# A change to a kernel

A Trainium2 kernel in raw Bass. Each change is traced through the code before it is run; then its result is given, and at the end why.

## The inputs

From the reference program:

~~~python
D_MODEL = 1024
BATCH = 1
SEQ = 512
DEPTH = 1
HEAD_DIM = 64
ATTN_WIDTH = D_MODEL // 2
ATTN_HEADS = ATTN_WIDTH // HEAD_DIM
MOBA_BLOCK = 256
MOBA_TOPK = 3
Q_CHUNK = 64
POOL_WIDTH = D_MODEL // 4
POOL_WINDOWS = (2, 4, 8, 16)
POOL_GROUPS = len(POOL_WINDOWS)
POOL_GROUP_DIM = POOL_WIDTH // POOL_GROUPS
CONV_WIDTH = D_MODEL // 4
CONV_KERNEL = 31
N_BRANCHES = 3
D_FF = -(-8 * D_MODEL // (3 * 256)) * 256
REL_BUCKETS = 32
REL_MAX_DIST = 128
EPS = 1e-6
NEG = -1e30
IN_WIDTH = 3 * ATTN_WIDTH + POOL_WIDTH + 2 * CONV_WIDTH + N_BRANCHES * D_MODEL
IN_SPLITS = [ATTN_WIDTH, 2 * ATTN_WIDTH, 3 * ATTN_WIDTH,
             3 * ATTN_WIDTH + POOL_WIDTH,
             3 * ATTN_WIDTH + POOL_WIDTH + 2 * CONV_WIDTH]
kernel_name = "hybrid_gated_moba_pool_conv_block"
_drawn_inputs = setup_inputs
def setup_inputs(seed: int = 0) -> dict:
    key = jax.random.key(seed)
    ks = jax.random.split(key, 20)
    def nrm(k, shape, s):
        return jax.random.normal(k, shape, jnp.float32) * s
    gd = POOL_GROUP_DIM
    return {
        "x": nrm(ks[0], (BATCH, SEQ, D_MODEL), 1.0),
        "pre_mix_g": 1.0 + nrm(ks[1], (DEPTH, D_MODEL), 0.1),
        "w_in": nrm(ks[2], (DEPTH, D_MODEL, IN_WIDTH), D_MODEL ** -0.5),
        "b_gate": nrm(ks[3], (DEPTH, N_BRANCHES * D_MODEL), 0.1),
        "w_attn_o": nrm(ks[4], (DEPTH, ATTN_WIDTH, D_MODEL), ATTN_WIDTH ** -0.5),
        "rel_bias": nrm(ks[5], (REL_BUCKETS, ATTN_HEADS), 0.5),
        "w_pool_g": nrm(ks[6], (DEPTH, POOL_GROUPS, gd, gd), gd ** -0.5),
        "pool_scale": 1.0 + nrm(ks[7], (DEPTH, POOL_WIDTH), 0.1),
        "w_pool_o": nrm(ks[8], (DEPTH, POOL_WIDTH, D_MODEL), POOL_WIDTH ** -0.5),
        "w_dw": nrm(ks[9], (DEPTH, CONV_KERNEL, CONV_WIDTH), CONV_KERNEL ** -0.5),
        "b_dw": nrm(ks[10], (DEPTH, CONV_WIDTH), 0.02),
        "conv_ln_g": 1.0 + nrm(ks[11], (DEPTH, CONV_WIDTH), 0.1),
        "conv_ln_b": nrm(ks[12], (DEPTH, CONV_WIDTH), 0.02),
        "w_conv_o": nrm(ks[13], (DEPTH, CONV_WIDTH, D_MODEL), CONV_WIDTH ** -0.5),
        "w_out": nrm(ks[14], (DEPTH, D_MODEL, D_MODEL), D_MODEL ** -0.5),
        "post_mix_g": 1.0 + nrm(ks[15], (DEPTH, D_MODEL), 0.1),
        "pre_ffn_g": 1.0 + nrm(ks[16], (DEPTH, D_MODEL), 0.1),
        "w_ffn_in": nrm(ks[17], (DEPTH, D_MODEL, 2 * D_FF), D_MODEL ** -0.5),
        "w_ffn_out": nrm(ks[18], (DEPTH, D_FF, D_MODEL), D_FF ** -0.5),
        "post_ffn_g": 1.0 + nrm(ks[19], (DEPTH, D_MODEL), 0.1),
    }
def setup_inputs(seed=0):
    import zlib
    import numpy as np
    out = dict(_drawn_inputs(seed))
    spreads = {}
    factors = {'b_dw': 2.787, 'conv_ln_b': 6.365}
    for name, (base, spread) in spreads.items():
        noise = np.random.default_rng([zlib.crc32(name.encode()), seed]).standard_normal(out[name].shape)
        drawn = base * np.exp(spread * noise) if base else spread * noise
        out[name] = __import__('jax').numpy.asarray(drawn.astype(out[name].dtype))
    for name, factor in factors.items():
        out[name] = (out[name] * factor).astype(out[name].dtype)
    return out
~~~

## The kernel

This version passes the check below. Parts that the changes do not touch are left out, as marked.

~~~python
import math
from contextlib import ExitStack
import numpy as np
import concourse.bass as bass
from concourse import mybir
F32 = mybir.dt.float32
F32R = mybir.dt.float32r
BF16 = mybir.dt.bfloat16
ALU = mybir.AluOpType
ACT = mybir.ActivationFunctionType
P = 128
SEQ = 512
D_MODEL = 1024
DFF = 2816
TOK = SEQ // P
KT = D_MODEL // P
PAIRS = 4
HEAD = 64
ATT = 512
GATES = 3 * KT
COL_Q, COL_K, COL_V, COL_POOL = 0, ATT, 2 * ATT, 3 * ATT
COL_CONV = COL_POOL + 256
COL_GATE = COL_CONV + 512
CONV_K = 31
CONV_PAD = 32
POOL_PAD = 16
EPS = 1e-6
# ... lines 28 to 35 stand in the diff
FF_PLAIN = 2
U_DOWN = U_FF + 2 * FF_PLAIN
FF_PAIRS = FF_TILES - FF_PLAIN
FF_HALF = FF_TILES // 2
RING = 3
TOK_HALF = SEQ // 2
# ... lines 42 to 65 left out
    return sum(len(down_loads(m)) for m in range(n + 1))
# ... lines 67 to 73 left out
V_PRE, V_GATE, V_PSCALE, V_BDW, V_LNG, V_LNB, V_DW = 0, 8, 32, 34, 36, 38, 40
V_LEN = 40 + 2 * CONV_K
# ... lines 76 to 81 stand in the diff
          rel_bias, w_pool_g, pool_const, out):
    comb = nc.dram_tensor("comb", (4, FF_HALF * P, SEQ), F32, kind="Internal").ap()
    bias_scratch = nc.dram_tensor("bias_scratch", (2 * PAIRS, BIAS_LEN), F32, kind="Internal").ap()
    base = 16512
    def at(name, kb, shape, dtype=F32):
        return nc.alloc_sbuf_tensor_at(name, [P] + shape, dtype, offset=base + int(kb * 1024))
    raw = at("raw", 0, [RING, 1024])
    w_hi = at("w_hi", 12, [RING, 1024], F32R)
    w_lo = at("w_lo", 24, [RING, 1024], F32R)
    h_hi = at("h_hi", 36, [KT, SEQ], F32R)
    h_lo = at("h_lo", 52, [KT, SEQ], F32R)
    gate = at("gate", 68, [GATES, SEQ])
# ... lines 94 to 96 left out
    bias_vec = at("bias_vec", 72, [BIAS_LEN])
    junk_x = at("junk_x", 76, [D_MODEL + 8], BF16)
# ... lines 99 to 105 stand in the diff
    x_tok = at("x_tok", 162, [TOK, D_MODEL + 8])
# ... lines 107 to 113 stand in the diff
    pT_lo = at("pT_lo", 170, [TOK, SEQ], F32R)
    neg_logit = at("neg_logit", 178, [2, SEQ])
    prob = at("prob", 182, [2, SEQ])
    bias_h = at("bias_h", 186, [2, SEQ])
    t1 = at("t1", 190, [2, SEQ], F32R)
    t2 = at("t2", 194, [2, SEQ], F32R)
    t3 = at("t3", 198, [2, SEQ])
# ... lines 121 to 153 left out
    ident = at("ident", 202, [P])
    mean_w = at("mean_w", 202.5, [P], F32R)
    pool_w = at("pool_w", 203, [2, P])
    pool_w_hi = at("pool_w_hi", 204, [2, P], F32R)
    pool_w_lo = at("pool_w_lo", 205, [2, P], F32R)
    vec = at("vec", 206, [V_LEN])
    const = at("const", 206.5, [C_LEN])
    half_bias = at("half_bias", 206.75, [GATES])
    half_dw = at("half_dw", 207, [2 * CONV_K])
# ... lines 163 to 167 left out
    with ExitStack() as ctx:
        bank = [ctx.enter_context(nc.psum_tensor(f"bank{i}", [P, SEQ], F32)) for i in range(8)]
        def sem(name):
            return ctx.enter_context(nc.semaphore(name))
# ... lines 172 to 176 left out
        bias_stored, bias_full, out_stored = sem("bias_stored"), sem("bias_full"), sem("out_stored")
        hi_done, lo_done, unit_done = sem("hi_done"), sem("lo_done"), sem("unit_done")
        ident_done, prep_done, pads_done, pool_w_split = (
            sem("ident_done"), sem("prep_done"), sem("pads_done"), sem("pool_w_split"))
        bias_filled, bias_spread = sem("bias_filled"), sem("bias_spread")
        sq_done, pool_tick, rstd_done, xn_done, xt_done = (
            sem("sq_done"), sem("pool_tick"), sem("rstd_done"), sem("xn_done"), sem("xt_done"))
        h_hi_done, h_lo_done = sem("h_hi_done"), sem("h_lo_done")
        const_full, low_rest_done, eps_put = sem("const_full"), sem("low_rest_done"), sem("eps_put")
        acc_act, acc_dve, qk_hi, k_zeroed = sem("acc_act"), sem("acc_dve"), sem("qk_hi"), sem("k_zeroed")
        s_full, s_read, exp_done, inv_done, p_ready = (
# ... lines 188 to 193 stand in the diff
            sem("br_split"), sem("br_mm"), sem("br_act"), sem("br_ready"))
        sums_done, sums_scaled = sem("sums_done"), sem("sums_scaled")
        mix_read, mix_part, mix_sum, m_hi, m_lo = sem("mix_read"), sem("mix_part"), sem("mix_sum"), sem("m_hi"), sem("m_lo")
        d0_full, d1_full, yg_done, x1_done, h2_hi, h2_lo, xt2_done = (
            sem("d0_full"), sem("d1_full"), sem("yg_done"), sem("x1_done"), sem("h2_hi"), sem("h2_lo"),
# ... lines 199 to 214 left out
        comb_k = [comb[i].rearrange("(k p) n -> p k n", p=P) for i in range(4)]
        def whole(tile):
# ... lines 217 to 227 stand in the diff
                if not (isinstance(u, int) and u < RING):
                    sp.wait_ge(lo_done, u - RING + 1)
                sp.dma_start(view(raw[:, slot, :]), src).then_inc(raw_full[slot], 16)
            for t in range(TOK):
                sp.dma_start(x_tok[:, t, 0:D_MODEL], x[0, t * P:(t + 1) * P, :]).then_inc(x_full[t], 16)
            first = [COL_CONV + 256, COL_CONV, COL_CONV + 384, COL_CONV + 128, COL_POOL, COL_POOL + 128]
            sp.dma_start(vec[:, :], vecs).then_inc(vec_full, 16)
            sp.wait_ge(x_full[1], 16)
            for u, col in enumerate(first):
# ... lines 237 to 239 left out
                if u == RING + 1:
                    sp.wait_ge(bias_spread, 32)
                    sp.dma_start(bias_scratch, bias_vec[0:8, :]).then_inc(bias_stored, 16)
                if u == 2:
                    sp.dma_start(table[0:8, :], rel_bias).then_inc(tab_full, 16)
                    sp.dma_start(const[:, :], pool_const).then_inc(const_full, 16)
                    sp.wait_ge(prep_done, 1)
# ... lines 247 to 262 stand in the diff
                load(u, u % RING, w_branch[m], whole)
                if m == 3:
                    sp.wait_ge(vo_read, 12)
                    sp.dma_start(x1[:, 0:2, :], x_tiles[:, 0:2, :]).then_inc(x1_full[0], 16)
# ... lines 267 to 454 left out
        def _(act):
            def hi(u, slot):
                act.wait_ge(raw_full[slot], _raw_count(u, slot))
                if not (isinstance(u, int) and u < RING):
                    act.wait_ge(unit_done, in_ring(u) - RING + 1 if isinstance(u, int) else u)
                act.activation(w_hi[:, ring_slot(u, slot), :], raw[:, slot, :], ACT.Copy).then_inc(hi_done, 1)
            def ring_slot(u, slot):
                return in_ring(u) % RING
            def hi_at(u, slot, hslot, loads, done):
                act.wait_ge(raw_full[slot], loads)
                act.wait_ge(unit_done, done)
                act.activation(w_hi[:, hslot, :], raw[:, slot, :], ACT.Copy).then_inc(hi_done, 1)
# ... lines 467 to 488 left out
            for u in range(FIRST_UNITS):
                hi(u + 2, (u + 2) % RING)
                if u in (0, 2):
                    act.wait_ge(unit_done, u + 1)
                    act.activation(conv_gate[:, u // 2, :], bank[u % RING][:, :], ACT.Tanh, scale=0.5).then_inc(acc_act, 1)
# ... lines 494 to 499 stand in the diff
                if i >= 2:
                    act.wait_ge(t_full, 8 * p + i - 1)
                act.activation(prob[:, i % 2, 0:w], neg_logit[:, i % 2, 0:w], ACT.Exp, bias=neg_max[:, i:i + 1],
                               scale=-1.0, accum_out=row_sum[:, i:i + 1]).then_inc(exp_done, 1)
            def pT_hi_part(p, i):
# ... lines 505 to 577 stand in the diff
                    act.wait_ge(d_done, 2)
                    act.activation(t1[:, :, :], conv_acc[:, :, :], ACT.Copy).then_inc(ln_act, 1)
                if j == 1:
                    act.wait_ge(ln_dve, 2)
                    act.activation(t3[:, :, :], conv_acc[:, :, :], ACT.Square).then_inc(ln_act, 1)
                    act.wait_ge(ln_act, 2)
                    act.activation(t1[:, :, :], t3[:, :, :], ACT.Copy).then_inc(ln_act, 1)
                if j == 7:
                    act.wait_ge(ln_dve, 7)
                    for c in range(2):
                        act.activation(conv_acc[:, c, :], conv_acc[:, c, :], ACT.Identity,
                                       scale=vec[:, V_LNG + c:V_LNG + c + 1],
                                       bias=vec[:, V_LNB + c:V_LNB + c + 1]).then_inc(ln_act, 1)
                    act.wait_ge(ln_act, 6)
                    act.activation(t3[:, :, :], conv_acc[:, :, :], ACT.Tanh, scale=0.5).then_inc(ln_act, 1)
                if j == 6:
                    act.activation(t1[:, :, :], d_pool[:, :, :], ACT.Copy).then_inc(ln_act, 1)
                if j == 8:
                    for c in range(2):
                        act.wait_ge(br_mm, c + 1)
                        act.activation(br_hi[:, 4 + c, :], bank[5 + c][:, :], ACT.Copy,
# ... lines 599 to 607 stand in the diff
            def wo_hi_part(n):
# ... lines 609 to 611 left out
                act.activation(wo_hi[half][:, 2 * kp:2 * kp + 2, :], k2(raw[:, u % RING, :]), ACT.Copy).then_inc(hi_done, 1)
            def hi_int(u):
                hi_at(u, u % RING, in_ring(u) % RING, 16 * (u // RING + 1), in_ring(u) - RING + 1)
            for m in range(KT):
                u = U_MIX + m
# ... lines 617 to 623 stand in the diff
                    wo_hi_part(3)
# ... lines 625 to 813 left out
        def _(dve):
# ... lines 815 to 817 left out
            def lo_at(slot, hslot, count):
                lo(w_lo[:, hslot, :], slot, (raw[:, slot, :], w_hi[:, hslot, :].bitcast(F32)), count)
            def lo_int(u):
                lo_at(u % RING, in_ring(u) % RING, u + 1)
# ... lines 822 to 850 left out
            for u in range(FIRST_UNITS):
                lo_int(u + 2)
                if u in (1, 3):
# ... lines 854 to 856 left out
                    dve.scalar_tensor_tensor(out=u_conv[:, c, CONV_PAD:], in0=conv_gate[:, c, :], scalar=1.0,
                                             in1=bank[u % RING][:, :], op0=ALU.add, op1=ALU.mult).then_inc(acc_dve, 1)
                if u == 4:
                    dve.wait_ge(acc_dve, 2)
                    dve.wait_ge(prep_done, 4)
                    for c in range(2):
# ... lines 863 to 877 stand in the diff
                if i == 0:
                    dve.wait_ge(bias_full, 16 * p + 16)
                if i >= 2:
                    dve.wait_ge(exp_done, 8 * p + i - 1)
                dve.wait_ge(s_full, 8 * p + i + 1)
                dve.memset(spare[:, i:i + 1], 0.0)
                dve.tensor_tensor_reduce(neg_logit[:, i % 2, 0:w], bank[3 + i % 2][:, 0:w],
                                         bias_h[:, head, w - 1::-1], -0.125, 3e38, ALU.add, ALU.min,
                                         neg_max[:, i:i + 1]).then_inc(s_read, 1)
            def normalise(p, g):
                dve.wait_ge(exp_done, 8 * p + 2 * g + 2)
                dve.reciprocal(row_inv[:, 2 * g:2 * g + 2], row_sum[:, 2 * g:2 * g + 2]).then_inc(inv_done, 1)
                dve.wait_ge(inv_done, 4 * p + g + 1)
                for i in (2 * g, 2 * g + 1):
                    w = (i % 4 + 1) * P
                    dve.tensor_scalar(prob[:, i % 2, 0:w], prob[:, i % 2, 0:w], row_inv[:, i:i + 1], None, ALU.mult)\
                       .then_inc(p_ready, 1)
            def pT_lo_part(p, i):
                qt = i % 4
                dve.wait_ge(t_hi, 8 * p + i + 1)
                dve.tensor_tensor(pT_lo[:, 0:qt + 1, qt * P:(qt + 1) * P],
                                  bank[5 + i % 2][:, 0:(qt + 1) * P].rearrange("p (k c) -> p k c", c=P),
                                  pT_hi[:, 0:qt + 1, qt * P:(qt + 1) * P].bitcast(F32), ALU.subtract).then_inc(t_read, 1)
# ... lines 901 to 908 stand in the diff
                dve.wait_ge(o_moved, 2 * p + 1 + head)
                rows = HEAD_ROWS[head]
                dve.tensor_tensor(o_sum[rows, :], bank[7][rows, :], o_sum[rows, :], ALU.add).then_inc(o_summed, 1)
            def o_lo_part(p, head):
                dve.wait_ge(vo_hi, 3 * p + 2 + head)
                rows = HEAD_ROWS[head]
                dve.tensor_tensor(br_lo[rows, p, :], o_sum[rows, :], br_hi[rows, p, :].bitcast(F32), ALU.subtract)\
                   .then_inc(vo_read, 1)
            def pool_diff(part):
                lo_row, s_ = ((0, sum_a), (64, sum_b))[part]
                rows = slice(lo_row, lo_row + 64)
# ... lines 920 to 922 left out
                dve.tensor_tensor(s_[rows, :, POOL_PAD:POOL_PAD + 16], s_[rows, :, POOL_PAD:POOL_PAD + 16],
                                  ratio[rows, :, :], ALU.mult).then_inc(sums_scaled, 1)
                dve.wait_ge(sums_scaled, part + 1)
                for c in range(2):
                    ins = dve.scalar_tensor_tensor(out=d_pool[rows, c, :], in0=s_[rows, c, POOL_PAD:],
# ... lines 928 to 976 stand in the diff
                            if j == 0:
# ... lines 978 to 984 stand in the diff
            def branch_steps(j):
                if j == 0:
                    dve.wait_ge(ln_act, 1)
                    dve.tensor_tensor(t2[:, :, :], conv_acc[:, :, :], t1[:, :, :].bitcast(F32), ALU.subtract)\
# ... lines 989 to 1020 left out
                if j == 8:
                    for c in range(2):
                        dve.wait_ge(br_act, 1 + c)
                        dve.scalar_tensor_tensor(out=br_lo[:, 4 + c, :], in0=bank[5 + c][:, :],
                                                 scalar=vec[:, V_PSCALE + c:V_PSCALE + c + 1],
                                                 in1=br_hi[:, 4 + c, :].bitcast(F32), op0=ALU.mult,
                                                 op1=ALU.subtract).then_inc(br_ready, 1)
                    dve.wait_ge(br_act, 3)
                    dve.wait_ge(ln_dve, 9)
# ... lines 1030 to 1039 stand in the diff
                   .then_inc(m_lo, 1)
            for m in range(KT):
                u = U_MIX + m
# ... lines 1043 to 1302 left out
        def _(pe):
            def mm3(dst, a_hi, a_lo, b_hi, b_lo, start, stop, resumed=False):
                pe.matmul(dst, a_hi, b_hi, start=start, stop=False, skip_group_check=resumed)
                pe.matmul(dst, a_hi, b_lo, start=False, stop=False, skip_group_check=resumed)
                return pe.matmul(dst, a_lo, b_hi, start=False, stop=stop, skip_group_check=resumed)
            def unit(slot, dst, m_hi_, m_lo_, before_k=None, cols=slice(0, SEQ)):
                for k in range(KT):
                    if before_k:
                        before_k(k)
                    ins = mm3(dst[:, cols], w_hi[:, slot, k * P:(k + 1) * P], w_lo[:, slot, k * P:(k + 1) * P],
                              m_hi_[:, k, cols], m_lo_[:, k, cols], k == 0, k == KT - 1)
                return ins
# ... lines 1315 to 1356 left out
            def scores(p, i):
                head, qt = divmod(i, 4)
                w = (qt + 1) * P
                q = slice(qt * P, qt * P + P)
                if i >= 2:
                    pe.wait_ge(s_read, 8 * p + i - 1)
                pe.matmul(bank[3 + i % 2][:, 0:w], q_parts[:, head, q], k_hi2[:, head, 0:w], start=True, stop=False)
                pe.matmul(bank[3 + i % 2][:, 0:w], q_parts[:, head, q], k_lo2[:, head, 0:w], start=False, stop=True)\
                  .then_inc(s_full, 1)
            def turn_probs(p, i):
                qt = i % 4
                pe.wait_ge(p_ready, 8 * p + i + 1)
                if i >= 2:
                    pe.wait_ge(t_read, 8 * p + i - 1)
                for kb in range(qt + 1):
# ... lines 1372 to 1382 stand in the diff
                for kb in range(TOK):
                    q = slice(kb * P, SEQ)
                    pe.matmul(bank[7][:, q], v_parts[:, head, kb, :], pT_hi[:, kb, q], start=kb == 0, stop=False)
# ... lines 1386 to 1470 stand in the diff
                if m == 0:
# ... lines 1472 to 1478 stand in the diff
                    if m == 0 and i:
                        pe.wait_ge(br_ready, 1 + i)
                    for k in ks:
                        ins = mm3(bank[MIX_BANK[m % 2] + i][:, :], w_hi[:, u % RING, k * P:(k + 1) * P],
# ... lines 1483 to 1485 left out
            def out_tile(half, t, ks):
                dst = bank[(D0, D1)[half][t]]
                for k in ks:
# ... lines 1489 to 1492 left out
                    ts = slice(t * P, (t + 1) * P)
# ... lines 1494 to 1610 left out
            for t in range(2):
                for n in range(DOWN_UNITS - RING, DOWN_UNITS):
# ... lines 1613 to 1615 left out
                    for i, (ph, k) in enumerate(down_steps(n)):
                        ins = down(n, i, ph, k, t)
                ins.then_inc(y1_full, 1)
# ... lines 1619 to 1624 stand in the diff
    near = [n if n < 16 else min(31, 16 + int(math.log(n / 16) / math.log(8) * 16)) for n in range(BIAS_LEN - P + 1)]
    return [(b, near.index(b), len(near) - near[::-1].index(b)) for b in range(32)]
def pooling_constants():
    c = np.zeros((P, C_LEN), np.float32)
    for tile in range(2):
        for half in range(2):
            w = (2, 4, 8, 16)[2 * tile + half]
            rows = slice(64 * half, 64 * half + 64)
# ... lines 1633 to 1635 left out
def kernel(**inputs):
# ... lines 1637 to 1641 left out
    def columns(v):
        return v.reshape(-1, P).T
    vecs = _np.concatenate(
        [columns(a["pre_mix_g"][0]), columns(a["b_gate"][0]), columns(a["pool_scale"][0]), columns(a["b_dw"][0]),
         columns(a["conv_ln_g"][0]), columns(a["conv_ln_b"][0]), a["w_dw"][0].T[:P], a["w_dw"][0].T[P:]], axis=1)
# ... lines 1647 to 1654 stand in the diff
             ("pool_const", pooling_constants())]
    nc = _bacc.Bacc("TRN2", target_bir_lowering=False, num_devices=1)
    arrays, args = {}, []
    for name, value in feeds:
# ... lines 1659 to 1666 left out
~~~

## The check

Each version is built for the chip and then run in the instruction-level simulator with its race detector on. The run must end, and the outputs must be finite and agree with the reference within bounds. A version can fail by a data race, a semaphore race, a deadlock, NaN or inf, wrong values, a read of memory that it has not written, or a refusal by the build. The simulator fills memory that was never written with NaN and refuses most reads of bytes that still belong to an earlier tile.

## Change 1, to the kernel above

~~~diff
--- before.py
+++ after.py
@@ -28,8 +28,10 @@
 BIAS_LEN = 640
 MASKED = -1e30
 FIRST_UNITS = 6
-PAIR_UNITS = 9
-U_MIX = FIRST_UNITS + PAIRS * PAIR_UNITS
+V_UNITS = 4
+PAIR_GATES = (5, 6, 6, 7)
+PAIR_STEPS = 9
+U_MIX = FIRST_UNITS + V_UNITS + 2 * PAIRS + sum(PAIR_GATES)
 U_OUT = U_MIX + KT
 U_FF = U_OUT + 8
 FF_TILES = DFF // P
@@ -76,6 +78,14 @@
 C_RATIO, C_INV = 0, 32
 C_LEN = 34
 HEAD_ROWS = (slice(0, HEAD), slice(HEAD, P))
+def pair_size(p):
+    return 2 + PAIR_GATES[p]
+def pair_first(p):
+    return FIRST_UNITS + V_UNITS + sum(pair_size(m) for m in range(p))
+def first_gate(p):
+    return sum(PAIR_GATES[:p])
+def unit_bank(u):
+    return (u if u < FIRST_UNITS else u - V_UNITS) % RING
 def in_ring(u):
     return u if u < U_OUT else u - 8
 def build(nc, x, w_in, w_branch, w_out, w_ffn_in, w_ffn_out, vecs, post_mix_g, pre_ffn_g, post_ffn_g,
@@ -99,7 +109,7 @@
     conv_gate = at("conv_gate", 96, [2, SEQ])
     u_pool = at("u_pool", 190, [2, POOL_PAD + SEQ])
     sum_a = at("sum_a", 194.25, [2, POOL_PAD + SEQ])
-    sum_b = at("sum_b", 104, [2, POOL_PAD + SEQ])
+    sum_b = at("sum_b", 118, [2, POOL_PAD + SEQ])
     u_conv = at("u_conv", 124, [2, CONV_PAD + SEQ])
     d_pool = at("d_pool", 140, [2, SEQ])
     conv_acc = at("conv_acc", 144, [2, SEQ])
@@ -107,7 +117,7 @@
     q_parts = at("q_parts", 148, [2, SEQ], F32R)
     k_hi2 = at("k_hi2", 152, [2, SEQ], F32R)
     k_lo2 = at("k_lo2", 112, [2, SEQ], F32R)
-    vT = at("vT", 156, [SEQ])
+    v_store = at("v_store", 100, [PAIRS, TOK, P])
     o_sum = at("o_sum", 156, [SEQ])
     v_parts = at("v_parts", 158, [2, TOK, P], F32R)
     pT_hi = at("pT_hi", 162, [TOK, SEQ], F32R)
@@ -188,6 +198,7 @@
             sem("s_full"), sem("s_read"), sem("exp_done"), sem("inv_done"), sem("p_ready"))
         t_full, t_hi, t_read = sem("t_full"), sem("t_hi"), sem("t_read")
         vo_full, vo_hi, vo_read = sem("vo_full"), sem("vo_hi"), sem("vo_read")
+        v_full, v_kept = sem("v_full"), sem("v_kept")
         o_moved, o_summed = sem("o_moved"), sem("o_summed")
         conv_step, ln_act, ln_dve, ln_mm, ln_rstd, d_done, br_split, br_mm, br_act, br_ready = (
             sem("conv_step"), sem("ln_act"), sem("ln_dve"), sem("ln_mm"), sem("ln_rstd"), sem("d_done"),
@@ -217,11 +228,15 @@
             return tile
         def k2(tile):
             return tile.rearrange("p (k c) -> p k c", k=2)
+        FIRST_FREED = [(acc_act, 1), (acc_dve, 1), (acc_act, 2), (acc_dve, 2), (acc_act, 3), (acc_act, 4)]
         def pair_unit_freed(p, j):
+            if j < 0 and p == 0:
+                return FIRST_FREED[j]
+            if j < 0:
+                return pair_unit_freed(p - 1, pair_size(p - 1) + j)
             if j < 2:
                 return acc_dve, 2 + 2 * p + j + 1
-            return acc_act, 4 + 7 * p + (j - 2) + 1
-        FIRST_FREED = [(acc_act, 1), (acc_dve, 1), (acc_act, 2), (acc_dve, 2), (acc_act, 3), (acc_act, 4)]
+            return acc_act, 4 + first_gate(p) + (j - 2) + 1
         @block.sync
         def _(sp):
             def load(u, slot, src, view):
@@ -247,16 +262,21 @@
                     for g in range(4):
                         r0, c = (g % 2) * 64, g // 2
                         sp.dma_start(pool_w[r0:r0 + 64, c, r0:r0 + 64], w_pool_g[0, g]).then_inc(pool_w_full, 16)
+            for n in range(V_UNITS):
+                u = FIRST_UNITS + n
+                load(u, u % RING, w_in[COL_V // P + n], whole)
             def pair_loads(p):
-                for j in range(PAIR_UNITS):
-                    tile = [COL_Q, COL_K, COL_V][j] // P + p if j < 3 else COL_GATE // P + 6 * p + (j - 3)
-                    load(FIRST_UNITS + PAIR_UNITS * p + j, j % RING,
-                         w_in[bass.ds(tile, 1), :, :].rearrange("a p c -> p (a c)"), whole)
-                    if j == 3:
+                for j in range(pair_size(p)):
+                    tile = [COL_Q, COL_K][j] // P + p if j < 2 else COL_GATE // P + first_gate(p) + (j - 2)
+                    u = pair_first(p) + j
+                    load(u, u % RING, w_in[tile], whole)
+                    if j == 4:
+                        if p:
+                            sp.wait_ge(s_read, 8 * p)
                         src = bass.AP(bias_scratch.tensor, p * (2 * BIAS_LEN), [[1, P], [BIAS_LEN, 2], [1, SEQ]])
                         sp.dma_start(bias_h[:, :, :], src).then_inc(bias_full, 16)
             sp.wait_ge(bias_stored, 16)
-            with sp.Fori(0, PAIRS) as p:
+            for p in range(PAIRS):
                 pair_loads(p)
             for m in range(KT):
                 u = U_MIX + m
@@ -494,6 +514,16 @@
                 if u >= 4:
                     act.wait_ge(unit_done, u + 1)
                     act.activation(u_pool[:, u - 4, POOL_PAD:], bank[u % RING][:, :], ACT.Copy).then_inc(acc_act, 1)
+            for n in range(V_UNITS):
+                hi(FIRST_UNITS + n + 2, (FIRST_UNITS + n + 2) % RING)
+            for t in range(TOK):
+                if t < TOK - 1:
+                    act.wait_ge(v_full, t + 1)
+                else:
+                    act.wait_ge(unit_done, FIRST_UNITS + V_UNITS)
+                act.activation(v_store[:, :, t, :], bank[V_BANK + t][:, :].rearrange("p (a c) -> p a c", c=P), ACT.Copy)\
+                   .then_inc(v_kept, 1)
+            act.wait_ge(v_kept, TOK)
             def exp(p, i):
                 w = (i % 4 + 1) * P
                 act.wait_ge(s_read, 8 * p + i + 1)
@@ -505,73 +535,80 @@
                 qt = i % 4
                 act.wait_ge(t_full, 8 * p + i + 1)
                 if i >= 4:
-                    act.wait_ge(vo_full, 3 * p + 2)
+                    act.wait_ge(vo_full, 2 * p + 1)
                 act.activation(pT_hi[:, 0:qt + 1, qt * P:(qt + 1) * P],
                                bank[5 + i % 2][:, 0:(qt + 1) * P].rearrange("p (k c) -> p k c", c=P),
                                ACT.Copy).then_inc(t_hi, 1)
             def v_hi_part(p):
-                act.wait_ge(vo_full, 3 * p + 1)
+                if p:
+                    act.wait_ge(vo_full, 2 * p)
                 for head, cols in enumerate(HEAD_ROWS):
-                    ins = act.activation(v_parts[:, head, :, cols],
-                                         bank[7][:, :].rearrange("p (k c) -> p k c", c=P)[:, :, cols], ACT.Copy)
+                    ins = act.activation(v_parts[:, head, :, cols], v_store[:, p, :, cols], ACT.Copy)
                 ins.then_inc(vo_hi, 1)
             def o_other_part(p, head):
-                act.wait_ge(vo_full, 3 * p + 2 + head)
+                act.wait_ge(vo_full, 2 * p + 1 + head)
+                if p:
+                    act.wait_ge(vo_read, 3 * (p - 1) + 2 + head)
                 act.activation(o_sum[HEAD_ROWS[head], :], bank[7][HEAD_ROWS[1 - head], :], ACT.Copy).then_inc(o_moved, 1)
             def o_hi_part(p, head):
                 act.wait_ge(o_summed, 2 * p + 1 + head)
                 rows = HEAD_ROWS[head]
                 act.activation(br_hi[rows, p, :], o_sum[rows, :], ACT.Copy).then_inc(vo_hi, 1)
-            def pair_steps(p, last):
-                for j in range(PAIR_UNITS):
-                    u = FIRST_UNITS + PAIR_UNITS * p + j
-                    hi_at(u + 2, (j + 2) % RING, (j + 2) % RING, 16 * (3 * p + 3 + (j + 2) // 3), u)
-                    if j == 3:
-                        exp(p, 0)
-                        exp(p, 1)
-                    if j == 4:
-                        v_hi_part(p)
-                        pT_hi_part(p, 0)
-                        pT_hi_part(p, 1)
-                        exp(p, 2)
-                        exp(p, 3)
-                    if j == 5:
-                        pT_hi_part(p, 2)
-                        pT_hi_part(p, 3)
-                        exp(p, 4)
-                        exp(p, 5)
-                    if j == 6:
-                        o_other_part(p, 0)
-                        pT_hi_part(p, 4)
-                        pT_hi_part(p, 5)
-                        o_hi_part(p, 0)
-                        exp(p, 6)
-                        exp(p, 7)
-                    if j == 7:
-                        pT_hi_part(p, 6)
-                        pT_hi_part(p, 7)
-                    if j == 8:
-                        o_other_part(p, 1)
-                        o_hi_part(p, 1)
-                    if last:
+            def attention_step(p, s):
+                if s == 2:
+                    v_hi_part(p)
+                if s == 3:
+                    exp(p, 0)
+                    exp(p, 1)
+                if s == 4:
+                    pT_hi_part(p, 0)
+                    pT_hi_part(p, 1)
+                    exp(p, 2)
+                    exp(p, 3)
+                if s == 5:
+                    pT_hi_part(p, 2)
+                    pT_hi_part(p, 3)
+                    exp(p, 4)
+                    exp(p, 5)
+                if s == 6:
+                    o_other_part(p, 0)
+                    pT_hi_part(p, 4)
+                    pT_hi_part(p, 5)
+                    o_hi_part(p, 0)
+                    exp(p, 6)
+                    exp(p, 7)
+                if s == 7:
+                    pT_hi_part(p, 6)
+                    pT_hi_part(p, 7)
+                if s == 8:
+                    o_other_part(p, 1)
+                    o_hi_part(p, 1)
+            def pair_steps(p):
+                for j in range(pair_size(p)):
+                    u = pair_first(p) + j
+                    src = bank[unit_bank(u)]
+                    hi(u + 2, (u + 2) % RING)
+                    if p and pair_size(p - 1) + j < PAIR_STEPS:
+                        attention_step(p - 1, pair_size(p - 1) + j)
+                    attention_step(p, j)
+                    if p == PAIRS - 1:
                         branch_steps(j)
                     act.wait_ge(unit_done, u + 1)
                     if j == 0:
                         for head, rows in enumerate(HEAD_ROWS):
-                            ins = act.activation(q_parts[rows, head, :], bank[j % RING][rows, :], ACT.Copy)
+                            ins = act.activation(q_parts[rows, head, :], src[rows, :], ACT.Copy)
                         ins.then_inc(qk_hi, 1)
                     elif j == 1:
                         for head, rows in enumerate(HEAD_ROWS):
                             for to in HEAD_ROWS:
-                                ins = act.activation(k_hi2[to, head, :], bank[j % RING][rows, :], ACT.Copy)
+                                ins = act.activation(k_hi2[to, head, :], src[rows, :], ACT.Copy)
                         ins.then_inc(qk_hi, 1)
-                    elif j == 2:
-                        act.wait_ge(acc_dve, 2 * p + 3)
-                        act.activation(vT[:, :], bank[j % RING][:, :], ACT.Copy).then_inc(acc_act, 1)
                     else:
-                        g = 6 * p + (j - 3)
-                        act.activation(gate[:, g, :], bank[j % RING][:, :], ACT.Tanh, scale=0.5,
-                                       bias=half_bias[:, bass.ds(g, 1)]).then_inc(acc_act, 1)
+                        g = first_gate(p) + (j - 2)
+                        if p == PAIRS - 1 and j == 3:
+                            act.wait_ge(vo_read, 3 * p + 1)
+                        act.activation(gate[:, g, :], src[:, :], ACT.Tanh, scale=0.5,
+                                       bias=half_bias[:, g:g + 1]).then_inc(acc_act, 1)
             def branch_steps(j):
                 if j == 0:
                     act.wait_ge(conv_step, 2 * CONV_K)
@@ -599,9 +636,8 @@
                                        scale=vec[:, V_PSCALE + c:V_PSCALE + c + 1]).then_inc(br_act, 1)
                     act.wait_ge(ln_dve, 9)
                     act.activation(br_hi[:, 6:8, :], t3[:, :, :], ACT.Copy, scale=0.5).then_inc(br_act, 1)
-            with act.Fori(0, PAIRS - 1) as p:
-                pair_steps(p, False)
-            pair_steps(PAIRS - 1, True)
+            for p in range(PAIRS):
+                pair_steps(p)
             def merged_hi(m):
                 act.wait_ge(mix_sum, m + 1)
                 act.activation(h_hi[:, m, :], mix[:, m % 2, 0, :], ACT.Copy).then_inc(m_hi, 1)
@@ -617,7 +653,7 @@
                 if u + 2 < U_OUT:
                     hi_int(u + 2)
                 else:
-                    act.wait_ge(vo_full, 12)
+                    act.wait_ge(vo_full, 2 * PAIRS)
                     wo_hi_part(u + 2 - U_OUT)
                 if m == KT - 1:
                     wo_hi_part(2)
@@ -863,15 +899,16 @@
                         w = c * CONV_K + CONV_K - 1
                         dve.tensor_scalar(conv_acc[:, c, :], u_conv[:, c, CONV_PAD:], half_dw[:, w:w + 1],
                                           vec[:, V_BDW + c:V_BDW + c + 1], ALU.mult, ALU.add).then_inc(conv_step, 1)
+            for n in range(V_UNITS):
+                lo_int(FIRST_UNITS + n + 2)
             dve.wait_ge(pads_done, 2)
             dve.wait_ge(const_full, 16)
-            def taps(p, s0):
-                for s in (s0, s0 + 1):
-                    tap = 10 * p + s
+            def taps(first):
+                for tap in (first, first + 1):
                     for c in range(2):
                         dve.wait_ge(conv_step, 2 * tap + (2 + c - 1))
-                        dve.scalar_tensor_tensor(out=conv_acc[:, c, :], in0=u_conv[:, c, bass.ds(tap + 2, SEQ)],
-                                                 scalar=half_dw[:, bass.ds(tap + c * CONV_K, 1)],
+                        dve.scalar_tensor_tensor(out=conv_acc[:, c, :], in0=u_conv[:, c, tap + 2:tap + 2 + SEQ],
+                                                 scalar=half_dw[:, tap + c * CONV_K:tap + c * CONV_K + 1],
                                                  in1=conv_acc[:, c, :], op0=ALU.mult, op1=ALU.add).then_inc(conv_step, 1)
             def logits(p, i):
                 head, w = i // 4, (i % 4 + 1) * P
@@ -901,8 +938,7 @@
             def v_lo_part(p):
                 dve.wait_ge(vo_hi, 3 * p + 1)
                 for head, cols in enumerate(HEAD_ROWS):
-                    ins = dve.tensor_tensor(v_parts[:, head, :, HEAD_ROWS[1 - head]],
-                                            bank[7][:, :].rearrange("p (k c) -> p k c", c=P)[:, :, cols],
+                    ins = dve.tensor_tensor(v_parts[:, head, :, HEAD_ROWS[1 - head]], v_store[:, p, :, cols],
                                             v_parts[:, head, :, cols].bitcast(F32), ALU.subtract)
                 ins.then_inc(vo_read, 1)
             def o_sum_part(p, head):
@@ -928,49 +964,54 @@
                                                    scalar=const[rows, C_INV + c:C_INV + c + 1],
                                                    in1=u_pool[rows, c, POOL_PAD:], op0=ALU.mult, op1=ALU.subtract)
                 ins.then_inc(d_done, 1)
-            def pair_steps(p, last, first=False):
-                for j in range(PAIR_UNITS):
-                    lo_at((j + 2) % RING, (j + 2) % RING, PAIR_UNITS * p + (FIRST_UNITS + j + 3))
-                    if j == 3:
-                        logits(p, 0)
-                        logits(p, 1)
-                        normalise(p, 0)
-                    if j == 4:
-                        logits(p, 2)
-                        logits(p, 3)
-                        v_lo_part(p)
-                        pT_lo_part(p, 0)
-                        pT_lo_part(p, 1)
-                        normalise(p, 1)
-                    if j == 5:
-                        logits(p, 4)
-                        logits(p, 5)
-                        pT_lo_part(p, 2)
-                        pT_lo_part(p, 3)
-                        normalise(p, 2)
-                    if j == 6:
-                        logits(p, 6)
-                        logits(p, 7)
-                        o_sum_part(p, 0)
-                        pT_lo_part(p, 4)
-                        pT_lo_part(p, 5)
-                        o_lo_part(p, 0)
-                        normalise(p, 3)
-                    if j == 7:
-                        pT_lo_part(p, 6)
-                        pT_lo_part(p, 7)
-                    if j == 8:
-                        o_sum_part(p, 1)
-                        o_lo_part(p, 1)
-                    if last:
+            TAPS = ({1: 0, 2: 2, 3: 4, 6: 6}, {0: 8, 1: 10, 2: 12, 6: 14, 7: 16},
+                    {0: 18, 1: 20, 2: 22, 3: 24, 6: 26, 7: 28}, {})
+            def attention_step(p, s):
+                if s == 2:
+                    v_lo_part(p)
+                if s == 3:
+                    logits(p, 0)
+                    logits(p, 1)
+                    normalise(p, 0)
+                if s == 4:
+                    logits(p, 2)
+                    logits(p, 3)
+                    pT_lo_part(p, 0)
+                    pT_lo_part(p, 1)
+                    normalise(p, 1)
+                if s == 5:
+                    logits(p, 4)
+                    logits(p, 5)
+                    pT_lo_part(p, 2)
+                    pT_lo_part(p, 3)
+                    normalise(p, 2)
+                if s == 6:
+                    logits(p, 6)
+                    logits(p, 7)
+                    o_sum_part(p, 0)
+                    pT_lo_part(p, 4)
+                    pT_lo_part(p, 5)
+                    o_lo_part(p, 0)
+                    normalise(p, 3)
+                if s == 7:
+                    pT_lo_part(p, 6)
+                    pT_lo_part(p, 7)
+                if s == 8:
+                    o_sum_part(p, 1)
+                    o_lo_part(p, 1)
+            def pair_steps(p):
+                for j in range(pair_size(p)):
+                    u = pair_first(p) + j
+                    lo_int(u + 2)
+                    if p and pair_size(p - 1) + j < PAIR_STEPS:
+                        attention_step(p - 1, pair_size(p - 1) + j)
+                    attention_step(p, j)
+                    if p == PAIRS - 1:
                         branch_steps(j)
-                    elif first:
-                        if j in (1, 2, 3, 7, 8):
-                            taps(p, {1: 0, 2: 2, 3: 4, 7: 6, 8: 8}[j])
-                        if j in (4, 5):
-                            pool_diff(j - 4)
-                    elif j in (0, 1, 2, 7, 8):
-                        taps(p, {0: 0, 1: 2, 2: 4, 7: 6, 8: 8}[j])
+                    if j in TAPS[p]:
+                        taps(TAPS[p][j])
+                    if p == 0 and j in (4, 5):
+                        pool_diff(j - 4)
                     if j < 2:
                         dve.wait_ge(qk_hi, 2 * p + j + 1)
                         for head, rows in enumerate(HEAD_ROWS):
@@ -978,7 +1019,7 @@
                                 dst, part = q_parts[HEAD_ROWS[1 - head], head, :], q_parts[rows, head, :]
                             else:
                                 dst, part = k_lo2[rows, head, :], k_hi2[rows, head, :]
-                            ins = dve.tensor_tensor(dst, bank[j % RING][rows, :], part.bitcast(F32), ALU.subtract)
+                            ins = dve.tensor_tensor(dst, bank[unit_bank(u)][rows, :], part.bitcast(F32), ALU.subtract)
                         ins.then_inc(acc_dve, 1)
             def over_tiles(ap):
                 return ap.rearrange("p (a t) -> p a t", a=1).to_broadcast([P, 2, SEQ])
@@ -1030,10 +1071,8 @@
                     dve.scalar_tensor_tensor(out=br_lo[:, 6:8, :], in0=t3[:, :, :], scalar=0.5,
                                              in1=br_hi[:, 6:8, :].bitcast(F32), op0=ALU.mult, op1=ALU.subtract)\
                        .then_inc(br_ready, 1)
-            pair_steps(0, False, first=True)
-            with dve.Fori(1, PAIRS - 1) as p:
-                pair_steps(p, False)
-            pair_steps(PAIRS - 1, True)
+            for p in range(PAIRS):
+                pair_steps(p)
             def merged_lo(m):
                 dve.wait_ge(m_hi, m + 1)
                 dve.tensor_tensor(h_lo[:, m, :], mix[:, m % 2, 0, :], h_hi[:, m, :].bitcast(F32), ALU.subtract)\
@@ -1372,11 +1411,6 @@
                     ins = pe.transpose(bank[5 + i % 2][:, kb * P:(kb + 1) * P],
                                        prob[:, i % 2, kb * P:(kb + 1) * P], ident[:, :])
                 ins.then_inc(t_full, 1)
-            def turn_v(p):
-                pe.wait_ge(acc_act, 7 * p + 5)
-                for kb in range(TOK):
-                    ins = pe.transpose(bank[7][:, kb * P:(kb + 1) * P], vT[:, kb * P:(kb + 1) * P], ident[:, :])
-                ins.then_inc(vo_full, 1)
             def attend(p, head):
                 pe.wait_ge(t_read, 8 * p + 4 * head + 4)
                 pe.wait_ge(vo_read, 3 * p + 1 + head)
@@ -1386,85 +1420,99 @@
                     ins = pe.matmul(bank[7][:, q], v_parts[:, head, kb, :], pT_lo[:, kb, q], start=False,
                                     stop=kb == TOK - 1)
                 ins.then_inc(vo_full, 1)
-            def pair_steps(p, last):
-                for j in range(PAIR_UNITS):
-                    pe.wait_ge(lo_done, PAIR_UNITS * p + (FIRST_UNITS + j + 1))
-                    if j < RING:
-                        if isinstance(p, int):
-                            pe.wait_ge(*pair_unit_freed(p - 1, j + 6))
-                        else:
-                            pe.wait_ge(acc_act, 7 * p + (j + 2))
-                    else:
-                        pe.wait_ge(*pair_unit_freed(p, j - RING))
-                    unit(j % RING, bank[j % RING], h_hi, h_lo).then_inc(unit_done, 1)
-                    if last and j == 0:
-                        pe.wait_ge(ln_dve, 1)
-                        pe.wait_ge(t_read, 8 * p)
-                        for n, part in enumerate((t1, t2)):
-                            for c in range(2):
-                                ins = pe.matmul(bank[5][:, :], mean_w[:, :], part[:, c, :], start=(n + c == 0),
-                                                stop=(n + c == 2))
+            def v_unit(n):
+                u = FIRST_UNITS + n
+                pe.wait_ge(lo_done, u + 1)
+                for t in range(TOK):
+                    ts = slice(t * P, (t + 1) * P)
+                    for i in range(2):
+                        k, cols = 2 * n + i, slice(i * SEQ, (i + 1) * SEQ)
+                        ins = mm3(bank[V_BANK + t][:, :], h_hi[:, k, ts], h_lo[:, k, ts], w_hi[:, u % RING, cols],
+                                  w_lo[:, u % RING, cols], k == 0, k == KT - 1)
+                    if n == V_UNITS - 1 and t < TOK - 1:
+                        ins.then_inc(v_full, 1)
+                ins.then_inc(unit_done, 1)
+            for n in range(V_UNITS):
+                v_unit(n)
+            def attention_step(p, j):
+                last = p == PAIRS - 1
+                if last and j == 0:
+                    pe.wait_ge(ln_dve, 1)
+                    pe.wait_ge(t_read, 8 * p)
+                    for n, part in enumerate((t1, t2)):
+                        for c in range(2):
+                            ins = pe.matmul(bank[5][:, :], mean_w[:, :], part[:, c, :], start=(n + c == 0),
+                                            stop=(n + c == 2))
+                    ins.then_inc(ln_mm, 1)
+                if last and j == 2:
+                    pe.wait_ge(ln_dve, 3)
+                    for n, part in enumerate((t1, t2)):
+                        for c in range(2):
+                            ins = pe.matmul(bank[6][:, :], mean_w[:, :], part[:, c, :], start=(n + c == 0),
+                                            stop=(n + c == 2))
+                    ins.then_inc(ln_mm, 1)
+                if j == 2:
+                    pe.wait_ge(acc_dve, 2 * p + 4)
+                    if p == 0:
+                        pe.wait_ge(v_kept, TOK)
+                    scores(p, 0)
+                    scores(p, 1)
+                if j == 3:
+                    scores(p, 2)
+                    scores(p, 3)
+                    if last:
+                        pe.wait_ge(ln_dve, 4)
+                    turn_probs(p, 0)
+                    turn_probs(p, 1)
+                if j == 4:
+                    scores(p, 4)
+                    scores(p, 5)
+                    turn_probs(p, 2)
+                    turn_probs(p, 3)
+                    if last:
+                        pe.wait_ge(vo_read, 3 * p + 1)
+                        for t in range(TOK):
+                            ins = pe.transpose(bank[7][:, t * P:(t + 1) * P], t3[:, 0, t * P:(t + 1) * P], ident[:, :])
                         ins.then_inc(ln_mm, 1)
-                    if last and j == 2:
-                        pe.wait_ge(ln_dve, 3)
-                        for n, part in enumerate((t1, t2)):
-                            for c in range(2):
-                                ins = pe.matmul(bank[6][:, :], mean_w[:, :], part[:, c, :], start=(n + c == 0),
-                                                stop=(n + c == 2))
+                if j == 5:
+                    if last:
+                        pe.wait_ge(ln_dve, 5)
+                    attend(p, 0)
+                    scores(p, 6)
+                    scores(p, 7)
+                    turn_probs(p, 4)
+                    turn_probs(p, 5)
+                if j == 6:
+                    turn_probs(p, 6)
+                    turn_probs(p, 7)
+                    if last:
+                        pe.wait_ge(vo_read, 3 * p + 2)
+                        pe.wait_ge(ln_dve, 6)
+                        for t in range(TOK):
+                            ins = pe.transpose(bank[7][:, t * P:(t + 1) * P], t3[:, 1, t * P:(t + 1) * P], ident[:, :])
                         ins.then_inc(ln_mm, 1)
-                    if j == 2:
-                        pe.wait_ge(acc_dve, 2 * p + 4)
-                        scores(p, 0)
-                        scores(p, 1)
-                    if j == 3:
-                        turn_v(p)
-                        scores(p, 2)
-                        scores(p, 3)
-                        if last:
-                            pe.wait_ge(ln_dve, 4)
-                        turn_probs(p, 0)
-                        turn_probs(p, 1)
-                    if j == 4:
-                        scores(p, 4)
-                        scores(p, 5)
-                        turn_probs(p, 2)
-                        turn_probs(p, 3)
-                        if last:
-                            pe.wait_ge(vo_read, 3 * p + 1)
-                            for t in range(TOK):
-                                ins = pe.transpose(bank[7][:, t * P:(t + 1) * P], t3[:, 0, t * P:(t + 1) * P], ident[:, :])
-                            ins.then_inc(ln_mm, 1)
-                    if j == 5:
-                        if last:
-                            pe.wait_ge(ln_dve, 5)
-                        attend(p, 0)
-                        scores(p, 6)
-                        scores(p, 7)
-                        turn_probs(p, 4)
-                        turn_probs(p, 5)
-                    if j == 6:
-                        turn_probs(p, 6)
-                        turn_probs(p, 7)
-                        if last:
-                            pe.wait_ge(vo_read, 3 * p + 2)
-                            pe.wait_ge(ln_dve, 6)
-                            for t in range(TOK):
-                                ins = pe.transpose(bank[7][:, t * P:(t + 1) * P], t3[:, 1, t * P:(t + 1) * P], ident[:, :])
-                            ins.then_inc(ln_mm, 1)
-                    if j == 7:
-                        if last:
-                            pe.wait_ge(ln_dve, 7)
-                        attend(p, 1)
-                        if last:
-                            pe.wait_ge(br_split, 1)
-                            pe.wait_ge(pool_w_split, 2)
-                            for c in range(2):
-                                mm3(bank[5 + c][:, :], pool_w_hi[:, c, :], pool_w_lo[:, c, :], t1[:, c, :],
-                                    t2[:, c, :], True, True).then_inc(br_mm, 1)
+                if j == 7:
+                    if last:
+                        pe.wait_ge(ln_dve, 7)
+                    attend(p, 1)
+                    if last:
+                        pe.wait_ge(br_split, 1)
+                        pe.wait_ge(pool_w_split, 2)
+                        for c in range(2):
+                            mm3(bank[5 + c][:, :], pool_w_hi[:, c, :], pool_w_lo[:, c, :], t1[:, c, :],
+                                t2[:, c, :], True, True).then_inc(br_mm, 1)
+            def pair_steps(p):
+                for j in range(pair_size(p)):
+                    u = pair_first(p) + j
+                    pe.wait_ge(lo_done, u + 1)
+                    pe.wait_ge(*pair_unit_freed(p, j - RING))
+                    unit(u % RING, bank[unit_bank(u)], h_hi, h_lo).then_inc(unit_done, 1)
+                    if p and pair_size(p - 1) + j < PAIR_STEPS:
+                        attention_step(p - 1, pair_size(p - 1) + j)
+                    attention_step(p, j)
             pe.wait_ge(k_zeroed, 2)
-            with pe.Fori(0, PAIRS - 1) as p:
-                pair_steps(p, False)
-            pair_steps(PAIRS - 1, True)
+            for p in range(PAIRS):
+                pair_steps(p)
             for m in range(KT):
                 u = U_MIX + m
                 pe.wait_ge(lo_done, u + 1)
@@ -1472,7 +1520,7 @@
                     pe.wait_ge(s_read, 32)
                     pe.wait_ge(vo_read, 12)
                 elif m == 1:
-                    pe.wait_ge(acc_act, 32)
+                    pe.wait_ge(acc_act, 4 + GATES)
                 else:
                     pe.wait_ge(mix_read, m - 1)
                 for i, ks in enumerate((range(0, 4), range(4, 6), range(6, 8))):
@@ -1619,6 +1667,7 @@
 def _raw_count(u, slot):
     return 16 * (u // RING + 1)
 MIX_BANK = [3, 0]
+V_BANK = 3
 D0, D1 = [6, 7, 0, 1], [2, 3, 4, 5]
 FFB = [6, 2, 7, 3]
 def bias_buckets():
@@ -1647,8 +1696,11 @@
     w_branch = _np.concatenate([a["w_attn_o"][0], a["w_pool_o"][0], a["w_conv_o"][0]], axis=0)
     def units(w):
         return w.reshape(KT, P, -1, P).transpose(2, 1, 0, 3).reshape(-1, P, KT * P)
+    w_in = units(a["w_in"][0])
+    w_v = a["w_in"][0][:, COL_V:COL_POOL].reshape(V_UNITS, 2, P, ATT).transpose(0, 2, 1, 3).reshape(V_UNITS, P, KT * P)
+    w_in[COL_V // P:COL_POOL // P] = w_v
     w_out = a["w_out"][0].reshape(TOK, 2, P, 2, SEQ).transpose(3, 0, 2, 1, 4).reshape(2, TOK, P, 2 * SEQ)
-    feeds = [("x", a["x"]), ("w_in", units(a["w_in"][0])), ("w_branch", units(w_branch)), ("w_out", w_out),
+    feeds = [("x", a["x"]), ("w_in", w_in), ("w_branch", units(w_branch)), ("w_out", w_out),
              ("w_ffn_in", units(a["w_ffn_in"][0])), ("w_ffn_out", a["w_ffn_out"]), ("vecs", vecs),
              ("post_mix_g", a["post_mix_g"]), ("pre_ffn_g", a["pre_ffn_g"]), ("post_ffn_g", a["post_ffn_g"]),
              ("rel_bias", a["rel_bias"].T), ("w_pool_g", a["w_pool_g"]),
~~~

### Trace

1. Hunks in order.
 - Constants: four V units, PAIR_GATES (5, 6, 6, 7), U_MIX.
 - Helpers: pair_size, pair_first, first_gate, unit_bank.
 - `sum_b` moves from 104 to 118. `vT` goes, and `v_store` is placed at 100.
 - Semaphores v_full and v_kept are added, and pair_unit_freed is rewritten.
 - SP: V loads, unrolled pair loads, bias load at j == 4 behind s_read.
 - ACT: v_store copies, attention steps that run on into the next pair, unrolled pairs, a vo_read wait before a gate. The wait before wo_hi becomes vo_full 8.
 - DVE: V splits, the TAPS table, v_lo from v_store.
 - PE: turn_v is removed, v_unit is added, steps carry over, acc_act 28 before the mix.
 - Host: w_v is put over tiles 8 to 11 of w_in.

2. Unit numbers. pair_size is 7, 8, 8, 9, and pair_first is 10, 17, 25, 33. U_MIX = 6+4+8+24 = 42, as before (6+36). ACT runs hi on 2..7, then 8..11, then 12..43, and the mix goes on at 44. DVE does the same with lo_int. For u = 12, slot 0 has had loads 0, 3, 6, 9, 12, and `_raw_count` gives 80. hi(12) waits for unit_done 10, so unit 9, the last user of slot 0, is over. Every split has exactly one load.

3. Banks 0..2. unit_bank(10) = 0, so pair 0 follows bank 2 of unit 5. The three j < 0 cases of pair 0 give FIRST_FREED[-3..-1] = (acc_dve,2), (acc_act,3), (acc_act,4), which free the banks of units 3, 4, 5. Pair 1, j=0 asks pair_unit_freed(0, 4) = acc_act 4+0+2+1 = 7, the third gate. Unit 14 had bank 10%3 = 1, and unit 17 has 13%3 = 1. Pair 3, j=8 asks j=5: 4+17+3+1 = 25, and that gate is g=20, the 25th increment. In total acc_act is 4+24 = 28, which `4 + GATES` matches; vT's four are gone.

4. V arithmetic. w_v is (4,2,128,512) transposed to (4,128,2,512), so unit n holds rows of k=2n and 2n+1 in two 512-column halves, and `cols = i*SEQ` picks them. The product puts tokens on partitions and 512 columns in bank 3+t. Start is true only at k=0 and stop at k=7; each bank holds one group, so no first_mm clears another's bits (the Trainium skill's PSUM page: the zero region is one bank by quadrants written). v_store[:, a, t, c] is column 128a+c, what turn_v gave. The host assignment targets tiles 8..11 with shape (4,128,1024). The transposed reshape makes a fresh array; whether `a` holds numpy arrays is left out.

5. Handover of banks 3..6. ACT copies t=0..2 after v_full 1..3 and t=3 after unit_done 10. PE's `v_kept` wait for TOK stands before scores(0,0), the first new writer of bank 3. Banks 5 and 6 are written later on that queue. The earlier use of these banks by the norm stage is left out; V reads all of h_hi and h_lo, like the first units.

6. Does v_parts get overwritten while attend reads it? v_hi_part(p) waits vo_full 2p, and both attends of p-1 have then ended. PE's attend(p-1,1) is step 7, which pair p runs at j=0 or earlier; v_hi is s=2. The wait is satisfiable and sufficient. It also protects pT_hi for i < 4, since those writes come later on ACT.

7. The order of the counters in the overlap. For pair 1, steps 7 and 8 of pair 0 run at j=0 and j=1, and v_lo(1) at j=2. vo_read goes 1, 2, 3, then 4. vo_hi likewise. o_other(1,0) waits vo_read 2, which is o_lo(0,0); o_other(1,1) waits 3, o_lo(0,1). attend(1,0) waits vo_read 4, so bank 7 has been read by both engines.

8. q_parts and k parts of pair 1 are rewritten after unit_done of units 17 and 18. scores(0,7) was in step 5, earlier on PE, and the skill's TensorE page says matmuls complete in program order. prob[0] of pair 1 waits s_read 9, hence scores(1,0), which follows turn_probs(0,6) in step 6.

9. Does a gate tile land on live v_store? Gate g is at 68+2g KiB, v_store[p] at 100+2p, so g = 16+p. g16 is pair 2 j=7; g17 and g18 are pair 3 j=2 and j=3; their readers ended in earlier pairs. g19 is pair 3 j=4 and covers v_store[3], read by v_lo(3). ACT waits vo_read 10 at j=3, and 3*3+1 = 10 is v_lo(3). DVE reaches that at j=2 after vo_hi 10, given by ACT at j=2, so no cycle. k_lo2 is under g22 and g23, written at j=7 and 8, after scores(3,7).

10. sum_b spans 118 to 122.125 KiB, clear of k_lo2 (112..116) and u_conv (124). The tiles of 116..124 are left out, br_hi probably among them. If br_hi starts at 116, br_hi[0] ends at 118 and br_hi[1] is first written in pair 1, after pool_diff at pair 0, j=5. The printed lines show no overlap.

11. bias_h. For pair 1, SP waits s_read 8, reached at DVE step 6 in pair 0. logits(1,0) waits bias_full 32 at j=3. Before it DVE needs lo of unit 22 (j=5), loaded behind the bias load, whose s_read 8 is already there. It cannot lock. Each bias DMA waits for readers of the previous one, so no two are in flight.

12. Taps: pair 0 does 0..7, pair 1 8..17, pair 2 18..29. With the first, conv_step reaches 62 = 2*CONV_K. Tap 8, c=0 waits 17, the count after tap 7's c=0. The keys fit the pair sizes.

13. Last pair. Bank 5's mean waits t_read 24, given by pT_lo(2,7) in pair 2, j=7. o_other(2,1) and o_lo(2,1) run at j=0 before branch_steps. The transpose into bank 7 at j=4 waits vo_read 10, beyond 9, so earlier bank 7 readers are over. Mix m=0 waits vo_read 12, the full total; wo_hi waits vo_full 8 = 2*PAIRS.

14. Weighing. Counts, banks and lifetimes agree in every printed place. The riskiest new access is the gate g19 write over v_store[3], closed by `act.wait_ge(vo_read, 3 * p + 1)`. The remaining doubt is the unprinted allocation around 100..108 and 116..124. The forecast is that the version passes.

Verdict before the run: it passes the check (chance of passing: 83 in 100).

### Result

The version passed the check. It also gave the right result on a Trainium2 chip.

## Why change 1 passed

A near version failed with a data race:

~~~text
RaceCondition: Single-core race (core 0)
WRITE(bias_h_78) without proper synchronization with prior op READ(bias_h_78) which is DVE instruction #85, but this WRITE is only synchronized with DVE instructions through #83. The current op is SDMA packets on HWDGE queue of SP (qSPDynamicHW) engines 0,1,2,3,4,5,6,7,8,9,10,11,12,13,14,15 (#34 on engine 0).
[cut]
~~~

From that version to this one:

~~~diff
--- before.py
+++ after.py
@@ -271,5 +271,7 @@
                     u = pair_first(p) + j
                     load(u, u % RING, w_in[tile], whole)
-                    if j == 3:
+                    if j == 4:
+                        if p:
+                            sp.wait_ge(s_read, 8 * p)
                         src = bass.AP(bias_scratch.tensor, p * (2 * BIAS_LEN), [[1, P], [BIAS_LEN, 2], [1, SEQ]])
                         sp.dma_start(bias_h[:, :, :], src).then_inc(bias_full, 16)
~~~

The easiest break is the single `bias_h` buffer. SP runs ahead of DVE, held only by the weight ring, and DVE's `logits` of pair p-1 read `bias_h` up to i = 7, in step 6. The line that protects it is `sp.wait_ge(s_read, 8 * p)`. `s_read` rises once per logits instruction, so 8 means that all of pair 0's have finished.

The ring alone is too weak. At j == 3 of pair 1 the load of unit 20 waits for `lo_done` 18, given by the split of unit 17. DVE makes that split at pair 0, j=5, before logits 4 to 7. At j == 4, unit 21 waits for 19, whose split stands at j=6, still ahead of logits 6 and 7. So the later position narrows the gap, and only the wait closes it.

The near version loads at j == 3 with no wait. Its message names a DMA write of `bias_h` against a DVE read (#85), ordered only through #83. The pair is likely p = 1 against pair 0; the message does not say.

The older kernel had nine units per pair. Its load of unit 18 waited for `lo_done` 16, given at pair 0, j=7, after every logits of j=6. Shrinking the pairs removed that protection. The rule comes from the code's counts and the message.

The trace in hindsight. The forecast was right. Step 11 decided it: it found `s_read` 8 before pair 1's bias load and showed that the load cannot lock. It did not show that `lo_done` alone falls short, which the near run adds. Recounted: the unit numbers, 7 and 25 for the freed banks, 28 for `acc_act`, g = 16+p over `v_store`, 62 for `conv_step`, `t_read` 24 and the 4.125 KiB of `sum_b`. Step 10 rested on a guessed start of `br_hi`, step 4 on unprinted numpy arrays, and step 5 on an unprinted earlier use of banks 3 to 6; the pass and the right result on the chip settle all three for this version.

To carry over. When a loop's unit count or the position of a side load changes, recount which consumer step the ring's wait implies. If readers of the reused buffer come after that step, look for a wait on those readers' own semaphore.
